# A change to a kernel

A Trainium2 kernel in raw Bass. Each change is traced through the code before it is run; then its result is given, and at the end why.

## The inputs

From the reference program:

~~~python
D_MODEL = 1024
BATCH = 1
SEQ = 512
DEPTH = 1
HG_HEADS = 4
HG_KDIM = 128
HG_VDIM = 128
HG_WIDTH = HG_HEADS * HG_KDIM
HG_CHUNK = 64
ATT_GROUPS = ((128, 1), (512, 4), (2048, 16))
ATT_HEADS_PER_GROUP = 4
ATT_HEAD_DIM = 128
N_ATT_HEADS = ATT_HEADS_PER_GROUP * len(ATT_GROUPS)
ATT_QKV_WIDTH = N_ATT_HEADS * ATT_HEAD_DIM
ATT_WIDTH = ATT_HEADS_PER_GROUP * ATT_HEAD_DIM
ATT_BLOCK = 128
ALIBI_MAX = 8.0
COL_WIDTHS = (HG_WIDTH, HG_WIDTH, HG_HEADS * HG_VDIM, HG_HEADS * HG_VDIM,
              ATT_QKV_WIDTH, ATT_QKV_WIDTH, ATT_QKV_WIDTH, D_MODEL, D_MODEL)
IN_COLS = sum(COL_WIDTHS)
D_FF = 2816
CONV_W = 3
N_MOD = 6
EPS = 1e-6
kernel_name = "hybrid_hgrn2_dilated_attn_convffn_adaln"
_drawn_inputs = setup_inputs
def setup_inputs(seed: int = 0) -> dict:
    key = jax.random.key(seed)
    ks = jax.random.split(key, 18)
    nrm = jax.random.normal
    f32 = jnp.float32
    D = D_MODEL
    return {
        "x": nrm(ks[0], (BATCH, SEQ, D), f32),
        "c": nrm(ks[1], (BATCH, D), f32),
        "w_ada": nrm(ks[2], (DEPTH, D, N_MOD * D), f32) * (0.5 * D ** -0.5),
        "b_ada": nrm(ks[3], (DEPTH, N_MOD * D), f32) * 0.01,
        "g_norm_mix": 1.0 + 0.02 * nrm(ks[4], (DEPTH, D), f32),
        "w_in": nrm(ks[5], (DEPTH, D, IN_COLS), f32) * D ** -0.5,
        "lb_logits": 0.1 * nrm(ks[6], (DEPTH + 1, HG_WIDTH), f32),
        "g_hg_norm": 1.0 + 0.02 * nrm(ks[7], (DEPTH, HG_HEADS, HG_VDIM), f32),
        "w_branch_a": nrm(ks[8], (DEPTH, HG_HEADS * HG_VDIM, D), f32) * (HG_HEADS * HG_VDIM) ** -0.5,
        "w_branch_b": nrm(ks[9], (DEPTH, ATT_WIDTH, D), f32) * ATT_WIDTH ** -0.5,
        "w_out": nrm(ks[10], (DEPTH, D, D), f32) * D ** -0.5,
        "g_norm_ffn": 1.0 + 0.02 * nrm(ks[11], (DEPTH, D), f32),
        "w_up": nrm(ks[12], (DEPTH, D, 2 * D_FF), f32) * D ** -0.5,
        "conv_w": nrm(ks[13], (DEPTH, CONV_W, D_FF), f32) * CONV_W ** -0.5,
        "conv_b": 0.01 * nrm(ks[14], (DEPTH, D_FF), f32),
        "w_down": nrm(ks[15], (DEPTH, D_FF, D), f32) * D_FF ** -0.5,
        "g_final": 1.0 + 0.02 * nrm(ks[16], (D,), f32),
    }
def setup_inputs(seed=0):
    import zlib
    import numpy as np
    out = dict(_drawn_inputs(seed))
    spreads = {}
    factors = {'b_ada': 3.143,
     'g_norm_mix': 4.412,
     'lb_logits': 8.0,
     'g_hg_norm': 7.074,
     'g_norm_ffn': 13.767,
     'conv_b': 39.059,
     'g_final': 8.287}
    for name, (base, spread) in spreads.items():
        noise = np.random.default_rng([zlib.crc32(name.encode()), seed]).standard_normal(out[name].shape)
        drawn = base * np.exp(spread * noise) if base else spread * noise
        out[name] = __import__('jax').numpy.asarray(drawn.astype(out[name].dtype))
    for name, factor in factors.items():
        out[name] = (out[name] * factor).astype(out[name].dtype)
    return out
~~~

## The kernel

This version passes the check below. Parts that the changes do not touch are left out, as marked.

~~~python
from contextlib import ExitStack
import numpy as np
import concourse.bass as bass
from concourse import mybir
F32 = mybir.dt.float32
F32R = mybir.dt.float32r
I8 = mybir.dt.int8
ALU = mybir.AluOpType
ACT = mybir.ActivationFunctionType
AX_X = mybir.AxisListType.X
P = 128
D = 1024
S = 512
KT = D // P
TT = S // P
# ... lines 16 to 23 left out
D_FF = 2816
FT = D_FF // P
EPS = 1e-6
# ... lines 27 to 37 left out
U_OUT = U_B + 2
U_UP = U_OUT + 4
# ... lines 40 to 66 left out
def plan_banks():
    uses, table, turn = [0] * 8, {}, {"gemm": 0, "small": 0, "start": 0, "fourth": 0, "turn": 0}
    def use(name, pool):
# ... lines 70 to 73 left out
        table[name] = (b, uses[b])
# ... lines 75 to 86 left out
    for u in range(U_UP):
        if u >= 2:
            for t in range(tiles_of(u)):
                use(("g", u, t), "gemm")
        for name in small_products(u):
            use(name, "small")
    for half in range(2):
# ... lines 94 to 100 stand in the diff
        table[("y", b // 2, b % 2)] = (b, uses[b])
    return table
def tiles_of(u):
    if U_PAIR <= u < U_HG:
        p, what = divmod(u - U_PAIR, 3)
        return 4 if what == 2 and pair(p)[2] == 1 else 2
    if U_HI <= u < U_PAIR or U_A <= u < U_UP:
# ... lines 108 to 146 left out
BANKS = plan_banks()
# ... lines 148 to 155 left out
def layer_kernel(nc, x, c, w_ada, b_ada, g_norm_mix, w_in, lb_logits, g_hg_norm, w_branch_a, w_branch_b, w_out,
                 g_norm_ffn, w_up, conv_w, conv_b, w_down, g_final, out):
    with ExitStack() as ctx:
# ... lines 159 to 161 left out
        raw = [at(f"w_raw{i}", 120 + 8 * i, [P, 2048]) for i in range(2)]
        whi = [at(f"w_hi{i}", 136 + 8 * i, [P, 2048], F32R) for i in range(2)]
        wlo = [at(f"w_lo{i}", 152 + 8 * i, [P, 2048], F32R) for i in range(2)]
# ... lines 165 to 167 left out
        h_hi = at("h_hi", 168, [P, KT, S], F32R)
        h_lo = at("h_lo", 184, [P, KT, S], F32R)
# ... lines 170 to 209 left out
        x1 = at("x1", 48, [P, TT, D])
        g1_row = at("g1_row", 72, [P, D])
        g2_row = at("g2_row", 112, [P, D])
        gf_row = at("gf_row", 108, [P, D])
# ... lines 214 to 217 left out
        conv = at("conv", 44, [P, 2, S])
        gelu = at("gelu", 116, [P, 2, S])
        xg = at("xg", 168, [P, TT, D])
        squares = at("squares", 184, [P, TT, D])
# ... lines 222 to 227 left out
        def small(name, cols, rows=P, dt=F32):
# ... lines 229 to 252 left out
        ssq = small("ssq", 12)
        ssp = small("ssp", 16)
        mean3 = small("mean3", 4)
        rstd = small("rstd", 12)
# ... lines 257 to 261 left out
        mhalf = small("mhalf", 4)
# ... lines 263 to 265 left out
        bank = [ctx.enter_context(nc.psum_tensor(f"bank{i}", [P, 512], F32)) for i in range(8)]
        def sem(name):
            return ctx.enter_context(nc.semaphore(name))
        full = [sem(f"bank_full{b}") for b in range(8)]
        free = [sem(f"bank_free{b}") for b in range(8)]
        raw_in = [sem(f"raw_in{i}") for i in range(2)]
        hi_done = sem("hi_done")
        share_in = [sem(f"share_in{j}") for j in range(KT // 2)]
        hi_share, lo_share = sem("hi_share"), sem("lo_share")
        lo_done = sem("lo_done")
# ... lines 276 to 286 left out
        gf_in = sem("gf_in")
# ... lines 288 to 294 left out
        sq_done = sem("sq_done")
        rstd_done = sem("rstd_done")
# ... lines 297 to 299 left out
        h2_lo_done = [[sem(f"h2_lo_{eng}_half{half}") for eng in ("dve", "pool")] for half in range(2)]
# ... lines 301 to 312 left out
        nmax_done, prob_done = sem("nmax_done"), sem("prob_done")
        pick_done = sem("pick_done")
        mdiff_done, wexp_done, crow_done = sem("mdiff_done"), sem("wexp_done"), sem("crow_done")
        ybfull_done, ybhi_done, yblo_done = sem("ybfull_done"), sem("ybhi_done"), sem("yblo_done")
        mfull_done, mhi_done, mlo_done = sem("mfull_done"), sem("mhi_done"), sem("mlo_done")
# ... lines 318 to 325 stand in the diff
            if n:
                eng.wait_ge(free[b], n)
            return bank[b]
        def filled(ins, name):
            ins.then_inc(full[BANKS[name][0]], 1)
        def ready(eng, name):
            b, n = BANKS[name]
            eng.wait_ge(full[b], n + 1)
            return bank[b]
        def release(ins, name):
            ins.then_inc(free[BANKS[name][0]], 1)
        def evacuated(eng, name):
            b, n = BANKS[name]
            eng.wait_ge(free[b], n + 1)
        def scaled_before(n):
            return START_ADA.index(n) * (KT - MOD_KTS)
        def h_part(k):
            return h_tmp[:, k % 4, :]
        HALF = [slice(0, S // 2), slice(S // 2, S)]
# ... lines 345 to 351 stand in the diff
            eng.wait_ge(h2_lo_done[half][h2_low_engine(half, k)], h2_low_count(half, k))
        def cols_of(w, c0):
            return w[0][:, bass.ds(c0, 256)].rearrange("(k p) c -> p k c", p=P)
        def unit_source(u):
            if u < U_PAIR:
# ... lines 357 to 369 left out
        out_tok = out[0].rearrange("(t p) d -> p t d", p=P)
        block = ctx.enter_context(nc.Block())
        @block.sync
        def _(sp):
            def rows(dst, r0, src, n):
                sp.dma_start(dst[r0:r0 + n, :], src).then_inc(vec_in, 16)
            def load_unit(u, src, slot):
                sp.wait_ge(hi_done, u - 1)
                sp.wait_ge(lo_done, u - 1)
                width = src.shape[2]
                sp.dma_start(raw[slot][:, :].rearrange("p (k c) -> p k c", c=width), src).then_inc(raw_in[slot], 16)
            sp.dma_start(c_rows[:, :], c.rearrange("b (k p) -> (b k) p", p=P)).then_inc(c_in, 16)
            for step, n in START:
                if step == "x":
                    for t in range(TT):
                        sp.dma_start(x_in[:, t, :], x_tok[:, t, :]).then_inc(x_in_s[t], 16)
# ... lines 386 to 393 left out
                if step == "ada":
                    sp.dma_start(ada[n][:, :, :], cols_of(w_ada, 256 * n)).then_inc(ada_in[n], 16)
                if step == "share":
                    for u in range(2):
                        sp.dma_start(raw[u][:, 512 * n:512 * n + 512].rearrange("p (k c) -> p k c", c=256),
                                     unit_source(u)[:, 2 * n:2 * n + 2, :]).then_inc(share_in[n], 16)
                if step == "unit":
                    sp.wait_ge(part_done, 5)
                    sp.dma_start(raw[2][:, :].rearrange("p (k c) -> p k c", c=256), unit_source(n)).then_inc(raw_in[0], 16)
            for u in range(U_UP):
                if u == U_B + 2:
                    ready(sp, ("g", U_B - 1, 3))
                    sp.wait_ge(yblo_done, HEADS)
                    sp.dma_start(x1[:, :, :], x_tok).then_inc(x_again, 16)
                    sp.dma_start(gf_row[:, :], g_final.rearrange("(a d) -> a d", a=1).broadcast_to([P, D])).then_inc(gf_in, 16)
                if u >= 3:
                    load_unit(u, unit_source(u), u % 2)
                if u == MOD_SLOT:
                    ready(sp, ("o", HEADS - 1))
                for n in MOD_UNITS.get(u, ()):
                    if n >= MOD_FIRST + 2:
                        sp.wait_ge(part_done, n - 1)
                    sp.dma_start(ada2[n % 2][:, :, :], cols_of(w_ada, 256 * n)).then_inc(ada2_in[n % 2], 16)
            with sp.Fori(0, FT // 2) as i:
                load_unit(2 * i + U_UP, cols_of(w_up, i * 256), 0)
                load_unit(2 * i + U_UP + 1, cols_of(w_up, i * 256 + D_FF), 1)
            def down_rows(i):
                return w_down[0][bass.ds(i * 256, 256), :].rearrange("(k p) c -> p k c", p=P)
            with sp.Fori(0, FT // 4) as i:
# ... lines 423 to 436 stand in the diff
            def link(ins):
                n_chain[0] += 1
                ins.then_inc(pchain, 1)
                pool.wait_ge(pchain, n_chain[0])
            def select(t, pattern, base, mult, op=ALU.is_ge, fill=0.0):
                link(pool.affine_select(out=t, in_=t, compare_op=op, fill=fill, base=base, pattern=pattern,
                                        channel_multiplier=mult))
            link(pool.memset(ident[:, :], 0.0))
            select(ident[:, :], [[-1, P]], 0, 1, ALU.not_equal, 1.0)
            link(pool.memset(ones[:, :], 1.0))
            link(pool.memset(mhalf[:, :], -0.5))
            pool.memset(epsc[:, :], EPS).then_inc(consts, 1)
            def inverse_root(first, n):
                cols = slice(first, first + n)
                link(pool.tensor_scalar(rstd[:, cols], ssq[:, cols], 1.0 / D, EPS, ALU.mult, ALU.add))
                pool.tensor_tensor(rstd[:, cols], rstd[:, cols], mhalf[:, 0:n], ALU.pow).then_inc(rstd_done, 1)
            def build_distances():
                link(pool.memset(diag[:, :], 1.0))
                select(diag[:, :].rearrange("p (a t) -> p a t", a=4), [[0, 4], [1, P]], 0, -1, ALU.is_equal)
                for dist, n in ((dist0, 2), (dist1, 1)):
                    link(pool.iota(dist[:, :], [[-1, n * P]], base=(n - 1) * P, channel_multiplier=1,
# ... lines 458 to 462 left out
            def build_masks(levels):
                for j in levels:
# ... lines 465 to 467 left out
                    link(pool.memset(masks[:, j, :], 1.0))
# ... lines 469 to 472 left out
            def low_h(k):
                pool.wait_ge(h_hi_done, k + 1)
                pool.tensor_tensor(h_lo[:, k, :], h_part(k), h_hi[:, k, :].bitcast(F32),
                                   ALU.subtract).then_inc(h_lo_done[1], 1)
            def low_h2(half, k):
                pool.wait_ge(h2_hi_done, half * KT + k + 1)
                pool.tensor_tensor(h_lo[:, k, HALF[half]], h2_part(half, k), h_hi[:, k, HALF[half]].bitcast(F32),
                                   ALU.subtract).then_inc(h2_lo_done[half][1], 1)
            def root2(t):
                pool.wait_ge(ssq_done, t + 1)
                pool.tensor_tensor(rstd[:, TT + t:TT + t + 1], ssq[:, TT + t:TT + t + 1], mhalf[:, 0:1],
# ... lines 484 to 491 stand in the diff
                    for k in range(MOD_KTS + 1, KT):
                        pool.wait_ge(scaled_done, scaled_before(n) + k - MOD_KTS + 1)
                        ins = pool.tensor_tensor(unit[:, MOD_KTS, :], unit[:, MOD_KTS, :], unit[:, k, :], ALU.add)
                        if k < KT - 1:
                            link(ins)
                    ins.then_inc(rest_done, 1)
                if step == "x":
                    pool.wait_ge(sq_done, TT)
                    inverse_root(0, TT)
                if step == "share":
                    for u in range(2):
                        cols = slice(512 * n, 512 * n + 512)
                        if n < KT // 2 - 1:
                            pool.wait_ge(hi_share, 2 * n + u + 1)
                        else:
                            pool.wait_ge(hi_done, u + 1)
                        pool.tensor_tensor(wlo[u][:, cols], raw[u][:, cols], whi[u][:, cols].bitcast(F32),
                                           ALU.subtract).then_inc(lo_share if n < KT // 2 - 1 else lo_done, 1)
                if step == "h":
                    low_h(2 * n + 1)
            low_part(2, 2)
            build_distances()
            for u, levels in ((3, (0,)), (4, (1, 2)), (5, (3, 4, 5))):
                low_part(u, u % 2)
                build_masks(levels)
            with pool.Fori(0, U_UP // 2 - 3) as i:
                low_part(2 * i + 6, 0)
                low_part(2 * i + 7, 1)
            low_part(U_UP, 0)
# ... lines 521 to 551 stand in the diff
                bufs = slot if bufs is None else bufs
                act.wait_ge(raw_in[slot], landed - 16)
                act.activation(whi[bufs][:, :], raw[bufs][:, :], ACT.Copy).then_inc(hi_done, 1)
            def unit_high(u):
                if u > U_DOWN + 1:
                    act.wait_ge(down_used, u - 1 - U_DOWN)
                elif u == 2:
                    act.wait_ge(part_done, 4)
                elif u > 2:
# ... lines 561 to 564 left out
            def first_h(j):
                act.wait_ge(mod1_done, j + 1)
                for k in (2 * j, 2 * j + 1):
# ... lines 568 to 570 left out
                    release(act.activation(h_part(k), b[:, :], ACT.Identity, scale=a1[:, k:k + 1],
                                           bias=mod[:, k:k + 1]), ("xT", 0, k))
                for k in (2 * j, 2 * j + 1):
                    evacuated(act, ("xT", 0, k))
                    act.activation(h_hi[:, k, :], h_part(k), ACT.Copy).then_inc(h_hi_done, 1)
# ... lines 576 to 578 left out
            for step, n in START:
# ... lines 580 to 584 left out
                if step == "x":
                    for t in range(TT):
                        act.wait_ge(x_in_s[t], 16)
                        act.activation(squares[:, t, :], x_in[:, t, :], ACT.Square,
                                       accum_out=ssq[:, t:t + 1]).then_inc(sq_done, 1)
                if step == "xn":
                    act.wait_ge(rstd_done, 1)
                    for t in range(TT // 2):
                        act.activation(xn_in[:, t, :], x_in[:, t, :], ACT.Copy, scale=rstd[:, t:t + 1]).then_inc(xn_done[0], 1)
                if step == "share":
# ... lines 595 to 598 left out
                    for u in range(2):
                        cols = slice(512 * n, 512 * n + 512)
                        act.activation(whi[u][:, cols], raw[u][:, cols],
                                       ACT.Copy).then_inc(hi_share if n < KT // 2 - 1 else hi_done, 1)
# ... lines 603 to 670 left out
            def softmax_exp(p):
                g, h0, _ = pair(p)
                for hh in range(2):
                    act.wait_ge(nmax_done, 2 * p + hh + 1)
                    at_ = 0
                    for q in range(TT):
                        n = sum(b[0] == q for b in blocks_of(p)) * P
                        col = (g * TT + q) * HEADS + h0 + hh
# ... lines 679 to 697 left out
            def evacuate(u):
# ... lines 699 to 709 left out
                elif U_PAIR <= u < U_HG:
# ... lines 711 to 719 left out
                elif U_HG <= u < U_GA:
# ... lines 721 to 730 left out
                elif U_GA <= u < U_A:
# ... lines 732 to 737 left out
                elif U_B <= u < U_OUT:
# ... lines 739 to 742 left out
                        act.wait_ge(mfull_done, f + 1)
                        act.activation(m_hi[:, f, :], sgb[:, f, :], ACT.Copy).then_inc(mhi_done, 1)
                elif u >= U_OUT:
                    v = u - U_OUT
                    for t in range(TT):
# ... lines 748 to 754 stand in the diff
                                       ACT.Square, accum_out=ssp[:, 4 * t + v:4 * t + v + 1]).then_inc(ssp_done, 1)
            def xn_again(t, cols):
                act.wait_ge(rstd_done, 2 + t)
                act.activation(xn_ffn[:, t, cols], x1[:, t, cols], ACT.Copy,
                               scale=rstd[:, TT + t:TT + t + 1]).then_inc(xn2_done[t], 1)
            def high_h2(half, k):
                j = k // 2
                b, n = BANKS["xT2", half, j]
                if k % 2:
                    evacuated(act, ("xT2", half, k // 2))
                else:
                    act.wait_ge(h2_tmp_done, half * KT // 2 + k // 2 + 1)
                act.activation(h_hi[:, k, HALF[half]], h2_part(half, k), ACT.Copy).then_inc(h2_hi_done, 1)
            for u in range(U_UP):
                if u >= 2:
# ... lines 770 to 815 stand in the diff
                return pe.matmul(o, lhsT, rhs, start=start, stop=stop, **kw)
            def transpose(o, i):
                return pe.transpose(o, i, ident[0:i.shape[0], 0:i.shape[0]])
            pe.wait_ge(consts, 1)
            pe.wait_ge(c_in, 16)
# ... lines 821 to 826 left out
            def modulation(b, col, n, sums):
                pe.wait_ge(part_done, n + 1)
                for t in range(2):
                    ins = mm(b[:, col + t:col + t + 1], sums[:, t * P:(t + 1) * P], ones[:, 0:1])
# ... lines 831 to 839 left out
            def unit_parts(u, slot, width):
                pe.wait_ge(lo_done, u + 1)
                return [w[slot][:, :].rearrange("p (k c) -> p k c", c=width) for w in (whi, wlo)]
            def three_passes(o, lhs, rhs, k, last_k, start=None, skip=False):
                for i, (a, bb) in enumerate(((0, 0), (0, 1), (1, 0))):
                    ins = mm(o, lhs[a], rhs[bb], start=(k == 0 and i == 0) if start is None else start and i == 0,
                             stop=k == last_k and i == 2, skip_group_check=skip)
# ... lines 847 to 851 left out
            def token_tile(o, parts, acts, tokens, kts=range(KT)):
                for k in kts:
                    if acts[0] is m_hi:
# ... lines 855 to 898 left out
            def scores(p):
                for hh in range(2):
                    for j in range(score_banks(p)):
# ... lines 902 to 906 left out
                        col = 0
# ... lines 908 to 911 left out
            def small(u):
# ... lines 913 to 947 left out
                if u == SLOT_O:
# ... lines 949 to 953 left out
                    for h in range(HEADS):
                        b = claim(pe, ("o", h))
                        for t in range(TT):
                            tok = slice(t * P, (t + 1) * P)
                            mm(b[:, tok], hv[:, t, h * P:(h + 1) * P], scT[:, h, tok], start=t == 0, stop=False,
                               skip_group_check=True)
# ... lines 960 to 970 left out
                for p in range(PAIRS):
# ... lines 972 to 986 left out
                    if u == s + 1:
                        for hh in range(2):
# ... lines 989 to 991 left out
                            for n in range(n_blocks):
                                j, col = block_bank(p, n)
# ... lines 994 to 996 left out
                    if u == s + 2:
# ... lines 998 to 1003 left out
                        for hh in range(2):
# ... lines 1005 to 1008 left out
                            for n, (q, k) in enumerate(blocks):
                                first = n == 0 or blocks[n - 1][0] != q
                                last = n == len(blocks) - 1 or blocks[n + 1][0] != q
# ... lines 1012 to 1014 left out
                if u in (SLOT_STAT, SLOT_STAT + 1):
                    name, src = (("mT", nmax), ("sT", ssum))[u - SLOT_STAT]
                    for g in range(NG):
                        b = claim(pe, (name, g))
                        for q in range(TT):
                            col = (g * TT + q) * HEADS
# ... lines 1021 to 1040 left out
                if u in MOD_UNITS:
                    b = claim(pe, ("mod2", u))
                    for i, n in enumerate(MOD_UNITS[u]):
                        ins = modulation(b, 2 * i, n, part2[n % 4])
                    filled(ins, ("mod2", u))
            def growing_products(j, u):
                if j < KT // 2 - 1:
                    pe.wait_ge(lo_share, 2 * j + u + 1)
                else:
                    pe.wait_ge(lo_done, u + 1)
                parts = [w[u][:, :].rearrange("p (k c) -> p k c", c=256) for w in (whi, wlo)]
                for t in range(2):
                    b = claim(pe, ("g", u, t)) if j == 0 else bank[BANKS["g", u, t][0]]
                    for k in (2 * j, 2 * j + 1):
                        if t == 0:
                            pe.wait_ge(h_lo_done[k % 2], k // 2 + 1)
                        ins = three_passes(b[:, :], [w[:, k, t * P:(t + 1) * P] for w in parts],
                                           [a[:, k, :] for a in (h_hi, h_lo)], k, KT - 1, skip=True)
# ... lines 1059 to 1076 left out
            for u in range(U_UP):
# ... lines 1078 to 1080 left out
            def two_banks(name):
                return [BANKS[f"{name}{t}"] for t in range(2)]
            def up_step(bks, parts, k, cols, last):
                for t, (bk, _) in enumerate(bks):
                    ins = three_passes(bank[bk][:, cols], [a[:, k, t * P:(t + 1) * P] for a in parts],
                                       [a[:, k, cols] for a in (h_hi, h_lo)], k, KT - 1, skip=True)
                    if k == KT - 1 and last:
                        ins.then_inc(full[bk], 1)
            def up_tiles(name, half, i):
                parts = unit_parts(2 * i + U_UP + half, half, 256)
                for bk, n in two_banks(name):
# ... lines 1092 to 1097 stand in the diff
            for half in range(2):
                for k in range(KT):
                    h2_low_wait(pe, half, k)
# ... lines 1101 to 1110 stand in the diff
                pe.wait_ge(alo_done, 2 * i + 2)
                for t in range(TT):
                    tok = slice(t * P, (t + 1) * P)
                    for half in range(2):
                        if i == 0:
                            claim(pe, ("y", t, half))
                        for kk in range(2):
                            k = 2 * i + kk
                            ins = three_passes(bank[2 * t + half][:, :], [a[:, k, tok] for a in (act_hi, act_lo)],
                                               [w[:, kk, half * 512:half * 512 + 512] for w in parts], k, FT - 1)
                        if i == FT // 2 - 1:
                            filled(ins, ("y", t, half))
                if i < FT // 2 - 1:
                    ins.then_inc(down_used, 1)
        @block.vector
        def _(dve):
            n_chain = [0]
            def link(ins):
                n_chain[0] += 1
                ins.then_inc(dchain, 1)
                dve.wait_ge(dchain, n_chain[0])
            tt, ts, stt = dve.tensor_tensor, dve.tensor_scalar, dve.scalar_tensor_tensor
# ... lines 1133 to 1138 left out
            def partial_sums(unit, sums, kts=KT, rest=0):
                for k in range(kts):
                    dst = sums if k % 2 == 0 else unit[:, 1, :]
                    sc = csilu[:, k:k + 1]
                    if k >= 2:
                        dve.wait_ge(part_chain[k % 2], n_part[k % 2])
                        ins = stt(dst, unit[:, k, :], sc, dst, ALU.mult, ALU.add)
                    else:
                        ins = ts(dst, unit[:, k, :], sc, None, ALU.mult)
# ... lines 1148 to 1151 left out
                ins = tt(sums, sums, unit[:, 1, :], ALU.add)
                if rest:
                    link(ins)
                    dve.wait_ge(rest_done, rest)
                    ins = tt(sums, sums, unit[:, kts, :], ALU.add)
                ins.then_inc(part_done, 1)
            def low_h(k):
                dve.wait_ge(h_hi_done, k + 1)
                tt(h_lo[:, k, :], h_part(k), h_hi[:, k, :].bitcast(F32), ALU.subtract).then_inc(h_lo_done[k % 2], 1)
            def low_h2(half, k):
                dve.wait_ge(h2_hi_done, half * KT + k + 1)
                tt(h_lo[:, k, HALF[half]], h2_part(half, k), h_hi[:, k, HALF[half]].bitcast(F32),
                   ALU.subtract).then_inc(h2_lo_done[half][0], 1)
            for j in range(KT // 2):
                for i in range(2):
# ... lines 1167 to 1173 left out
                    elif i == 0:
                        dve.wait_ge(rstd_done, 1)
                        for t in range(TT // 2, TT):
                            dve.wait_ge(x_in_s[t], 16)
                            ts(xn_in[:, t, :], x_in[:, t, :], rstd[:, t:t + 1], None, ALU.mult).then_inc(xn_done[1], 1)
                if j == 0:
# ... lines 1180 to 1182 left out
                    tt(lbd[:, :], vec[:, LB:LB + 4], vec[:, LB + 4:LB + 8], ALU.subtract).then_inc(lbd_done, 1)
                b = ready(dve, ("mod1", j))
                cols, scales = slice(2 * j, 2 * j + 2), slice(KT + 2 * j, KT + 2 * j + 2)
# ... lines 1186 to 1203 left out
            def small_results(u):
# ... lines 1205 to 1211 left out
                if u - 1 in MOD_UNITS:
                    units = MOD_UNITS[u - 1]
                    b = ready(dve, ("mod2", u - 1))
                    cols = slice(2 * units[0], 2 * units[-1] + 2)
                    release(tt(mod[:, cols], b[:, 0:2 * len(units)], vec[:, cols], ALU.add), ("mod2", u - 1))
                if u == max(MOD_UNITS) + 1:
# ... lines 1218 to 1221 left out
                    ts(gp[:, 8:16], mod[:, 40:48], 1.0, None, ALU.add).then_inc(gp_done, 1)
# ... lines 1223 to 1230 left out
                if u == SLOT_KDT:
# ... lines 1232 to 1235 left out
                    tt(dc, pc[:, :, CHUNK - 1:CHUNK].broadcast_to([P, HEADS * NCHUNK, CHUNK]), pc, ALU.subtract).then_inc(kdif_done, 1)
# ... lines 1237 to 1291 left out
            def level_factors(j):
# ... lines 1293 to 1300 left out
                tt(v["d"][:, :, 0, :], total, v["p"][:, :, 0, :], ALU.subtract).then_inc(d1_done, 1)
# ... lines 1302 to 1304 left out
                tt(v["p"][:, :, 1, :], v["p"][:, :, 1, :], total, ALU.add).then_inc(p_done, 1)
            def states(chunks):
                for c in chunks:
# ... lines 1308 to 1312 left out
                    else:
                        src = st_a[:, c - 1, :] if c < 5 else st_b[:, c - 5, :]
                        for h in range(HEADS):
                            cols = slice(h * P, (h + 1) * P)
# ... lines 1317 to 1320 left out
            def softmax_max(p):
# ... lines 1322 to 1324 left out
                for hh in range(2):
# ... lines 1326 to 1351 left out
                    cols = slice(g * TT * HEADS + h0 + hh, (g + 1) * TT * HEADS, HEADS)
                    ts(nmax[:, cols], mx[:, 4 * hh:4 * hh + 4], -SCALE, None, ALU.mult).then_inc(nmax_done, 1)
            def group_weights():
# ... lines 1355 to 1372 left out
                tt(wg_lo[:, :, :], m_row[:, :, :], wg_hi[:, :, :].bitcast(F32), ALU.subtract).then_inc(crow_done, 1)
            def merge_groups(h):
# ... lines 1375 to 1380 left out
                tt(og[:, 0, h, :], og[:, 0, h, :], og[:, 2, h, :], ALU.add).then_inc(ybfull_done, 1)
                dve.wait_ge(ybhi_done, h + 1)
                tt(yb_lo[:, h, :], og[:, 0, h, :], yb_hi[:, h, :].bitcast(F32), ALU.subtract).then_inc(yblo_done, 1)
            def evacuate(u):
# ... lines 1385 to 1390 left out
                elif u < U_HI:
                    for t in range(2):
# ... lines 1393 to 1395 left out
                        ts(hk[:, h, :], hp[:, h, :], -1.0, 1.0, ALU.mult, ALU.add).then_inc(f_done, 1)
# ... lines 1397 to 1420 left out
                elif u < U_GA:
# ... lines 1422 to 1428 left out
                    for t in range(2):
                        h = 2 * (u - U_HG) + t
                        dve.wait_ge(yahi_done, h + 1)
                        tt(ya_lo[:, h, :], yh[:, h, :], ya_hi[:, h, :].bitcast(F32), ALU.subtract).then_inc(yalo_done, 1)
# ... lines 1433 to 1441 left out
                elif U_B <= u < U_OUT:
                    for t in range(4):
# ... lines 1444 to 1447 left out
                        tt(sgb[:, f, :], sgb[:, f, :], sga[:, f, :], ALU.add).then_inc(mfull_done, 1)
                        dve.wait_ge(mhi_done, f + 1)
                        tt(m_lo[:, f, :], sgb[:, f, :], m_hi[:, f, :].bitcast(F32), ALU.subtract).then_inc(mlo_done, 1)
                elif u >= U_OUT:
# ... lines 1452 to 1455 left out
                    if u == U_UP - 1:
                        last_tiles()
                    else:
                        for t in range(TT):
                            residual(u, t)
            def residual(u, t):
                cols = slice(256 * (u - U_OUT), 256 * (u - U_OUT) + 256)
                b = ready(dve, ("g", u, t))
                link(tt(b[:, 0:256], b[:, 0:256], g1_row[:, cols], ALU.mult))
                release(tt(x1[:, t, cols], x1[:, t, cols], b[:, 0:256], ALU.add), ("g", u, t))
            def mean_square(t):
                dve.wait_ge(ssp_done, 3 * TT + t + 1)
                stt(ssq[:, TT + t:TT + t + 1], ssp[:, 4 * t + 3:4 * t + 4], 1.0 / D, mean3[:, t:t + 1], ALU.mult,
                    ALU.add).then_inc(ssq_done, 1)
            def xn_again(t, cols):
                dve.wait_ge(rstd_done, 2 + t)
                ts(xn_ffn[:, t, cols], x1[:, t, cols], rstd[:, TT + t:TT + t + 1], None, ALU.mult).then_inc(xn2_done[t], 1)
            def last_tiles():
                u = U_UP - 1
                dve.wait_ge(ssp_done, 3 * TT)
                link(dve.tensor_reduce(mean3[:, :], ssp[:, :].rearrange("p (t v) -> p t v", v=4)[:, :, 0:3], AX_X, ALU.add))
                link(ts(mean3[:, :], mean3[:, :], 1.0 / D, EPS, ALU.mult, ALU.add))
                residual(u, 0)
                residual(u, 1)
                mean_square(0)
                mean_square(1)
                xn_again(1, slice(0, D))
                residual(u, 2)
                mean_square(2)
# ... lines 1485 to 1509 stand in the diff
                for n in MOD_UNITS.get(u, ()):
                    dve.wait_ge(ada2_in[n % 2], 16 * ((n - MOD_FIRST) // 2 + 1))
                    if n >= MOD_FIRST + 4:
                        ready(dve, ("mod2", max(v for v in MOD_UNITS if MOD_UNITS[v][0] <= n - 4)))
                    partial_sums(ada2[n % 2], part2[n % 4][:, :])
                evacuate(u)
                if u == SLOT_SS + 1:
                    for h in range(HEADS):
                        dve.wait_ge(rs_done, h + 1)
                        stt(yh[:, h, :], o_sb[:, h, :], vec[:, G_HG + h:G_HG + h + 1], o_rs[:, h, :], ALU.mult, ALU.mult)
            CW = convc[:, :]
# ... lines 1521 to 1533 stand in the diff
                    dve.wait_ge(gelu_done, 2 * i + t + 1)
                    tt(gelu[:, t, :], gelu[:, t, :], bank[bk][:, :], ALU.mult).then_inc(free[bk], 1)
                for t in range(2):
                    dve.wait_ge(ahi_done, 2 * i + t + 1)
                    hi = act_hi[:, bass.ds(2 * i + t, 1), :].rearrange("p a s -> p (a s)")
                    lo = act_lo[:, bass.ds(2 * i + t, 1), :].rearrange("p a s -> p (a s)")
                    tt(lo, gelu[:, t, :], hi.bitcast(F32), ALU.subtract).then_inc(alo_done, 1)
# ... lines 1541 to 1557 stand in the diff
_OUT = ((1, 512, 1024), "float32")
def kernel(**inputs):
    import concourse.bacc as _bacc
    from concourse.bass_utils import run_bass_kernel_spmd as _run
    nc = _bacc.Bacc("TRN2", target_bir_lowering=False, num_devices=1)
# ... lines 1563 to 1572 left out
~~~

## The check

Each version is built for the chip and then run in the instruction-level simulator with its race detector on. The run must end, and the outputs must be finite and agree with the reference within bounds. A version can fail by a data race, a semaphore race, a deadlock, NaN or inf, wrong values, a read of memory that it has not written, or a refusal by the build. The simulator fills memory that was never written with NaN and refuses most reads of bytes that still belong to an earlier tile.

## Change 1, to the kernel above

~~~diff
--- before.py
+++ after.py
@@ -94,7 +94,8 @@
         for j in range(KT // 2):
             use(("xT2", half, j), "turn")
     base = list(uses)
-    for i, name in enumerate(("gate0", "gate1", "val0", "val1")):
+    last = table["g", U_UP - 1, 3][0]
+    for name, i in zip(("gate0", "gate1", "val0", "val1"), [b for b in range(3) if b != last] + [last, 3]):
         table[name] = (i, base[i])
         uses[i] += FT // 2
     for b in range(8):
@@ -318,8 +319,9 @@
         gp_done = sem("gp_done")
         conv0_done, tap_done, gelu_done, ahi_done, alo_done = (
             sem("conv0_done"), sem("tap_done"), sem("gelu_done"), sem("ahi_done"), sem("alo_done"))
-        xg_done, xg_last = sem("xg_done"), sem("xg_last")
-        y_last = [sem("y_last_tile_2"), sem("y_last_half_0"), sem("y_last_half_1")]
+        xg_done = sem("xg_done")
+        mean_last = sem("mean_last")
+        y_last = [sem(f"y_tile{t}_half{half}") for t in (TT - 2, TT - 1) for half in range(2)]
         x2_done, y_done, out_done = sem("x2_done"), sem("y_done"), sem("out_done")
         def claim(eng, name):
             b, n = BANKS[name]
@@ -345,7 +347,7 @@
         def h2_part(half, k):
             return h_tmp2[k // 2 % 2][:, k % 2, HALF[half]]
         def h2_low_engine(half, k):
-            return 1 if k % 2 and (half, k) != (1, 1) else 0
+            return k % 2
         def h2_low_count(half, k):
             return sum(h2_low_engine(half, j) == h2_low_engine(half, k) for j in range(k + 1))
         def h2_low_wait(eng, half, k):
@@ -423,14 +425,14 @@
                 load_unit(2 * i + U_DOWN, down_rows(2 * i), 0)
                 load_unit(2 * i + U_DOWN + 1, down_rows(2 * i + 1), 1)
             load_unit(N_UNITS - 1, down_rows(FT // 2 - 1), 0)
-            pieces = [(t, slice(0, D)) for t in range(TT - 1)] + [(TT - 1, slice(512 * i, 512 * i + 512)) for i in range(2)]
-            for i, (t, cols) in enumerate(pieces):
-                if t < TT - 2:
-                    sp.wait_ge(y_done, t + 1)
-                else:
-                    sp.wait_ge(y_last[i - (TT - 2)], 1)
+            for t in range(TT - 2):
+                sp.wait_ge(y_done, t + 1)
+                sp.dma_start(out_tok[:, t, :], x1[:, t, :]).then_inc(out_done, 16)
+            for t, half in ((TT - 2, 1), (TT - 1, 0), (TT - 1, 1), (TT - 2, 0)):
+                cols = slice(512 * half, 512 * half + 512)
+                sp.wait_ge(y_last[2 * (t - TT + 2) + half], 1)
                 sp.dma_start(out_tok[:, t, cols], x1[:, t, cols]).then_inc(out_done, 16)
-            sp.wait_ge(out_done, 16 * (TT + 1))
+            sp.wait_ge(out_done, 16 * (TT + 2))
         @block.gpsimd
         def _(pool):
             n_chain = [0]
@@ -484,8 +486,11 @@
                                    ALU.pow).then_inc(rstd_done, 1)
             def low_part(u, slot):
                 pool.wait_ge(hi_done, u + 1)
-                pool.tensor_tensor(wlo[slot][:, :], raw[slot][:, :], whi[slot][:, :].bitcast(F32),
-                                   ALU.subtract).then_inc(lo_done, 1)
+                for i in range(4):
+                    cols = slice(512 * i, 512 * i + 512)
+                    ins = pool.tensor_tensor(wlo[slot][:, cols], raw[slot][:, cols], whi[slot][:, cols].bitcast(F32),
+                                             ALU.subtract)
+                ins.then_inc(lo_done, 1)
             for step, n in START:
                 if step == "ada":
                     unit = ada[n]
@@ -521,31 +526,34 @@
             for t in range(TT - 1):
                 root2(t)
             low_h2(0, 1)
-            low_h2(0, 3)
             root2(TT - 1)
-            low_h2(0, 5)
-            low_h2(0, 7)
-            pool.wait_ge(hi_done, U_UP + 2)
-            for i in range(4):
-                cols = slice(512 * i, 512 * i + 512)
-                ins = pool.tensor_tensor(wlo[1][:, cols], raw[1][:, cols], whi[1][:, cols].bitcast(F32), ALU.subtract)
-            ins.then_inc(lo_done, 1)
             for k in range(3, KT, 2):
+                low_h2(0, k)
+            for k in range(1, KT, 2):
                 low_h2(1, k)
+            low_part(U_UP + 1, 1)
             with pool.Fori(0, (N_UNITS - U_UP) // 2 - 1) as i:
                 low_part(2 * i + U_UP + 2, 0)
                 low_part(2 * i + U_UP + 3, 1)
             low_part(N_UNITS - 1, 0)
-            for t in range(TT):
-                if t < TT - 2:
-                    if t == 0:
-                        pool.wait_ge(gf_in, 16)
-                    pool.wait_ge(x2_done, 2 * t + 2)
-                    pool.tensor_tensor(xg[:, t, :], x1[:, t, :], gf_row[:, :], ALU.mult).then_inc(xg_done, 1)
+            pool.wait_ge(gf_in, 16)
+            def final_weight(t, cols):
+                pool.wait_ge(x2_done, 2 * t + (2 if cols.stop == D else 1))
+                pool.tensor_tensor(xg[:, t, cols], x1[:, t, cols], gf_row[:, cols], ALU.mult).then_inc(xg_done, 1)
+            def last_root(t):
+                col = 2 * TT + t
+                pool.wait_ge(mean_last, t - (TT - 2) + 1)
+                pool.tensor_tensor(rstd[:, col:col + 1], ssq[:, col:col + 1], mhalf[:, 0:1], ALU.pow).then_inc(rstd_done, 1)
+            for t in range(TT - 2):
+                final_weight(t, slice(0, D))
                 pool.wait_ge(sq_done, TT + 2 * t + 2)
                 col = 2 * TT + t
                 link(pool.tensor_tensor(ssq[:, col:col + 1], ssp[:, 2 * t:2 * t + 1], ssp[:, 2 * t + 1:2 * t + 2], ALU.add))
                 inverse_root(col, 1)
+            final_weight(TT - 2, slice(512, D))
+            last_root(TT - 2)
+            final_weight(TT - 1, slice(0, 512))
+            last_root(TT - 1)
         @block.scalar
         def _(act):
             def high_part(slot, landed, bufs=None):
@@ -748,7 +756,7 @@
                         if u == U_UP - 1 and t == 2:
                             xn_again(0, slice(0, D))
                         if u == U_UP - 1 and t == TT - 1:
-                            for k in range(KT // 2):
+                            for k in range(2):
                                 high_h2(0, k)
                         evacuated(act, ("g", u, t))
                         act.activation(xn_ffn[:, t, 256 * v:256 * v + 256], x1[:, t, 256 * v:256 * v + 256],
@@ -770,46 +778,55 @@
                     unit_high(u + 1)
                 small_results(u)
                 evacuate(u)
-            for k in range(KT // 2, KT):
+            for k in range(2, 6):
                 high_h2(0, k)
             xn_again(TT - 1, slice(512, D))
+            for k in range(6, KT):
+                high_h2(0, k)
             high_part(1, 8 * (U_UP + 2))
             for k in range(KT):
                 high_h2(1, k)
             CW = convc[:, :]
             with act.Fori(0, FT // 2) as i:
                 for t in range(2):
-                    act.wait_ge(full[t], BANKS[f"gate{t}"][1] + 1 + i)
-                    act.activation(conv[:, t, :], bank[t][:, :], ACT.Identity,
+                    bk, n = BANKS[f"gate{t}"]
+                    act.wait_ge(full[bk], i + (n + 1))
+                    act.activation(conv[:, t, :], bank[bk][:, :], ACT.Identity,
                                    scale=CW[:, bass.ds(2 * i + (2 * FT + t), 1)],
                                    bias=CW[:, bass.ds(2 * i + (3 * FT + t), 1)]).then_inc(conv0_done, 1)
                 high_part(0, 8 * (U_UP + 4) + 16 * i)
                 for t in range(2):
-                    act.wait_ge(free[t], BANKS[f"gate{t}"][1] + 1 + i)
+                    bk, n = BANKS[f"gate{t}"]
+                    act.wait_ge(free[bk], i + (n + 1))
                     act.activation(gelu[:, t, :], conv[:, t, :], ACT.Gelu_apprx_tanh).then_inc(gelu_done, 1)
                 for t in range(2):
-                    act.wait_ge(free[2 + t], BANKS[f"val{t}"][1] + 1 + i)
+                    bk, n = BANKS[f"val{t}"]
+                    act.wait_ge(free[bk], i + (n + 1))
                     act.activation(act_hi[:, bass.ds(2 * i + t, 1), :].rearrange("p a s -> p (a s)"), gelu[:, t, :],
                                    ACT.Copy).then_inc(ahi_done, 1)
                 high_part(1, 8 * (U_UP + 4) + 16 * i)
             for u in range(U_DOWN + 2, N_UNITS):
                 unit_high(u)
             def scaled_out(t, cols, landed):
-                act.wait_ge(rstd_done, 2 + TT + t)
+                act.wait_ge(xg_done, t + 1)
                 act.activation(x1[:, t, cols], xg[:, t, cols], ACT.Copy,
                                scale=rstd[:, 2 * TT + t:2 * TT + t + 1]).then_inc(landed, 1)
+            def square(t, half):
+                act.wait_ge(x2_done, 2 * t + half + 1)
+                cols = slice(512 * half, 512 * half + 512)
+                act.activation(squares[:, t, cols], x1[:, t, cols], ACT.Square,
+                               accum_out=ssp[:, 2 * t + half:2 * t + half + 1]).then_inc(sq_done, 1)
             for t in range(TT):
-                for half in range(2):
-                    act.wait_ge(x2_done, 2 * t + half + 1)
-                    cols = slice(512 * half, 512 * half + 512)
-                    act.activation(squares[:, t, cols], x1[:, t, cols], ACT.Square,
-                                   accum_out=ssp[:, 2 * t + half:2 * t + half + 1]).then_inc(sq_done, 1)
+                square(t, 0)
+                if t == TT - 1:
+                    act.wait_ge(rstd_done, 2 + TT + t - 1)
+                    scaled_out(t - 1, slice(512, D), y_last[1])
+                square(t, 1)
                 if 0 < t < TT - 1:
-                    act.wait_ge(xg_done, t)
+                    act.wait_ge(rstd_done, 2 + TT + t - 1)
                     scaled_out(t - 1, slice(0, D), y_done)
-            act.wait_ge(xg_last, 1)
-            for half in range(2):
-                scaled_out(TT - 1, slice(512 * half, 512 * half + 512), y_last[half + 1])
+            act.wait_ge(rstd_done, 2 + TT + TT - 1)
+            scaled_out(TT - 1, slice(0, 512), y_last[2])
         @block.tensor
         def _(pe):
             def mm(o, lhsT, rhs, start=True, stop=True, **kw):
@@ -1092,6 +1109,22 @@
                     pe.wait_ge(free[bk], i + n)
                 for k in range(KT):
                     up_step(two_banks(name), parts, k, slice(0, S), True)
+            def first_values():
+                hi, lo = (w[1][:, :].rearrange("p (k c) -> p k c", c=256) for w in (whi, wlo))
+                pe.wait_ge(hi_done, U_UP + 2)
+                for bk, n in two_banks("val"):
+                    pe.wait_ge(free[bk], n)
+                for k in range(KT):
+                    for t, (bk, _) in enumerate(two_banks("val")):
+                        for a in (h_hi, h_lo):
+                            mm(bank[bk][:, :], hi[:, k, t * P:(t + 1) * P], a[:, k, :], k == 0 and a is h_hi, False,
+                               skip_group_check=True)
+                pe.wait_ge(lo_done, U_UP + 2)
+                for t, (bk, _) in enumerate(two_banks("val")):
+                    for k in range(KT):
+                        ins = mm(bank[bk][:, :], lo[:, k, t * P:(t + 1) * P], h_hi[:, k, :], False, k == KT - 1,
+                                 skip_group_check=True)
+                    ins.then_inc(full[bk], 1)
             parts = unit_parts(U_UP, 0, 256)
             for bk, n in two_banks("gate"):
                 pe.wait_ge(free[bk], n)
@@ -1101,10 +1134,10 @@
                     up_step(two_banks("gate"), parts, k, HALF[half], half == 1)
                     if half == 0 and k == 5:
                         turned(1)
+            first_values()
             with pe.Fori(0, FT // 2 - 1) as i:
-                up_tiles("val", 1, i)
                 up_tiles("gate", 0, i + 1)
-            up_tiles("val", 1, FT // 2 - 1)
+                up_tiles("val", 1, i + 1)
             for i in range(FT // 2):
                 u = U_DOWN + i
                 parts = unit_parts(u, u % 2, 1024)
@@ -1485,25 +1518,22 @@
                 for k in range(2):
                     make_h2(0, k)
                 low_h2(0, 0)
-                xn_again(2, slice(0, D))
+                residual(u, TT - 1)
                 for k in range(2, 4):
                     make_h2(0, k)
+                mean_square(TT - 1)
                 low_h2(0, 2)
-                residual(u, TT - 1)
+                xn_again(2, slice(0, D))
                 for k in range(4, 6):
                     make_h2(0, k)
-                mean_square(TT - 1)
                 low_h2(0, 4)
+                xn_again(TT - 1, slice(0, 512))
                 for k in range(6, KT):
                     make_h2(0, k)
                 low_h2(0, 6)
-                xn_again(TT - 1, slice(0, 512))
                 for k in range(KT):
                     make_h2(1, k)
-                    if k == 1:
-                        low_h2(1, 0)
-                        low_h2(1, 1)
-                    elif k % 2:
+                    if k % 2:
                         low_h2(1, k - 1)
             for u in range(U_UP):
                 small_results(u)
@@ -1521,13 +1551,14 @@
             with dve.Fori(0, FT // 2) as i:
                 for t in range(2):
                     dve.wait_ge(conv0_done, 2 * i + t + 1)
+                    bk = BANKS[f"gate{t}"][0]
                     tt_ = conv[:, t, 1:S]
-                    stt(tt_, bank[t][:, 0:S - 1], CW[:, bass.ds(2 * i + (FT + t), 1)], tt_, ALU.mult,
+                    stt(tt_, bank[bk][:, 0:S - 1], CW[:, bass.ds(2 * i + (FT + t), 1)], tt_, ALU.mult,
                         ALU.add).then_inc(tap_done, 1)
                     dve.wait_ge(tap_done, 2 * i + t + 1)
                     tt_ = conv[:, t, 2:S]
-                    stt(tt_, bank[t][:, 0:S - 2], CW[:, bass.ds(2 * i + t, 1)], tt_, ALU.mult,
-                        ALU.add).then_inc(free[t], 1)
+                    stt(tt_, bank[bk][:, 0:S - 2], CW[:, bass.ds(2 * i + t, 1)], tt_, ALU.mult,
+                        ALU.add).then_inc(free[bk], 1)
                 for t in range(2):
                     bk, n = BANKS[f"val{t}"]
                     dve.wait_ge(full[bk], i + (n + 1))
@@ -1541,17 +1572,29 @@
             dve.wait_ge(gf_in, 16)
             for i in range(2):
                 evacuated(dve, ("row", 1, i))
+            def mean(t):
+                col = 2 * TT + t
+                dve.wait_ge(sq_done, TT + 2 * t + 1)
+                link(ts(ssq[:, col:col + 1], ssp[:, 2 * t:2 * t + 1], 1.0 / D, EPS, ALU.mult, ALU.add))
+                dve.wait_ge(sq_done, TT + 2 * t + 2)
+                stt(ssq[:, col:col + 1], ssp[:, 2 * t + 1:2 * t + 2], 1.0 / D, ssq[:, col:col + 1], ALU.mult,
+                    ALU.add).then_inc(mean_last, 1)
             for t in range(TT):
                 for half in range(2):
                     cols = slice(512 * half, 512 * half + 512)
                     b = ready(dve, ("y", t, half))
-                    link(tt(gelu[:, half, :], b[:, :], g2_row[:, cols], ALU.mult))
-                    tt(x1[:, t, cols], x1[:, t, cols], gelu[:, half, :], ALU.add).then_inc(x2_done, 1)
+                    link(tt(b[:, :], b[:, :], g2_row[:, cols], ALU.mult))
+                    tt(x1[:, t, cols], x1[:, t, cols], b[:, :], ALU.add).then_inc(x2_done, 1)
+                    if t == TT - 1 and not half:
+                        mean(TT - 2)
+            t, cols = TT - 1, slice(512, D)
+            mean(t)
             dve.wait_ge(x2_done, 2 * TT)
-            tt(xg[:, TT - 1, :], x1[:, TT - 1, :], gf_row[:, :], ALU.mult).then_inc(xg_last, 1)
-            t = TT - 2
             dve.wait_ge(rstd_done, 2 + TT + t)
-            stt(x1[:, t, :], x1[:, t, :], rstd[:, 2 * TT + t:2 * TT + t + 1], gf_row[:, :], ALU.mult,
+            stt(x1[:, t, cols], x1[:, t, cols], rstd[:, 2 * TT + t:2 * TT + t + 1], gf_row[:, cols], ALU.mult,
+                ALU.mult).then_inc(y_last[3], 1)
+            t, cols = TT - 2, slice(0, 512)
+            stt(x1[:, t, cols], x1[:, t, cols], rstd[:, 2 * TT + t:2 * TT + t + 1], gf_row[:, cols], ALU.mult,
                 ALU.mult).then_inc(y_last[0], 1)
 _INS = ["x", "c", "w_ada", "b_ada", "g_norm_mix", "w_in", "lb_logits", "g_hg_norm", "w_branch_a", "w_branch_b",
         "w_out", "g_norm_ffn", "w_up", "conv_w", "conv_b", "w_down", "g_final"]
~~~

### Trace

1. Hunks in order.
- plan_banks: gate0, gate1, val0, val1 get banks from a list built on `last`, the bank of ("g", U_UP-1, 3).
- Semaphores: `xg_last` goes, `mean_last` comes, `y_last` becomes four.
- `h2_low_engine`: k % 2, so (1,1) moves from DVE to Pool.
- SP tail: six output DMAs instead of five.
- Pool: `low_part` in four pieces; low_h2, low_part and tail orders; `last_root`, `final_weight`.
- ACT: fewer high_h2 before the last residual; bank numbers from BANKS in the loop; tail reordered.
- PE: `first_values`; loop rotated to gate, val.
- DVE: last residual earlier; low_h2 for half 1; bank numbers; `mean`; y product left in PSUM; two half-row final scalings.

2. Bank list. For last = 0 the list is [1, 2, 0, 3]; for 1, [0, 2, 1, 3]; for 2, [0, 1, 2, 3]; for 3, [0, 1, 2, 3, 3], cut by zip to four; above 3, [0, 1, 2, last, 3]. Four distinct banks in each case, with `table[name] = (i, base[i])` and `uses[i] += FT // 2` agreeing. The y entries are read from `uses` afterwards. Could a gate now sit in a bank that the half 1 transposes use? Then `pe.wait_ge(free[bk], n)` would count releases that PE causes only later, at `turned(1)`. The banks of pool "turn" are in lines left out. The shape of the new list keeps bank 3 for val1 and draws both gates from 0 to 2, but it does not settle this. It stays a small open risk.

3. Every user of those banks. ACT waits `full[bk]` at `i + (n + 1)` and reads `bank[bk]`; DVE taps read `bank[bk]` and increment `free[bk]`; ACT's gelu waits `free[bk]` at n+1+i; the val side already used BANKS. PE's `two_banks` also uses BANKS. No literal bank index 0 to 3 is left in the printed part of the loop. DVE touches the gate bank only after conv0_done, so ACT and DVE never meet in one bank.

4. PE order. Before: gate 0, then (val i, gate i+1), then the last val. After: gate 0, val 0 in `first_values`, then gate i+1, val i+1 for i = 0 to FT//2-2 = 9, so the last pair is 10. The sequence is the same and nothing is skipped or doubled.

5. `first_values` sums. Per bank: k=0 with h_hi has start True, all others False; hi·h_hi, hi·h_lo for eight k, then lo·h_hi for eight k, stop at the last. The same three products as `three_passes`, in a different order, 512 columns, one bank. The two banks differ, so neither start clears the other's bits. Operands are the same F32R tensors as elsewhere.

6. Its waits. `hi_done >= U_UP + 2` means that ACT has written unit U_UP+1 into whi[1]. h_hi and h_lo were fully awaited by `h2_low_wait` over both halves. `lo_done >= U_UP + 2` comes from Pool's `low_part(U_UP + 1, 1)`. May whi[1] be overwritten early? The next `high_part(1, ...)` follows ACT's wait on the val banks' free, after DVE read them, after PE's last increment of full. Closed.

7. `low_part` in four pieces, increment on the fourth. Per the Trainium skill's GPSIMD page each core starts its share of the next instruction after finishing its share of this one, and completion needs all eight cores. So the fourth's completion covers the first three. No piece reads another's output. 4 × 512 = 2048 covers the slot.

8. h2 low parts. Engine k % 2: DVE 0,2,4,6, Pool 1,3,5,7, counts 1 to 4 for each half. Pool issues (0,1), root2(3), (0,3),(0,5),(0,7), then (1,1),(1,3),(1,5),(1,7). DVE issues `low_h2(1, k - 1)` at odd k: 0,2,4,6. All sixteen appear once, and counts match per-engine order.

9. Deadlock around the last residual. DVE: make (0,0),(0,1), low (0,0), residual 3, make 2,3, mean_square 3, low (0,2), xn 2, make 4,5, low (0,4), xn 3, make 6,7, low (0,6). ACT: high 0,1, then `evacuated` of g tile 3, square, high 2 to 5, xn 3, high 6,7. low (0,0) needs high 0: issued before ACT's wait. mean_square 3 needs ssp_done 16, which ACT gives after residual 3. Pool's root2(3) needs ssq_done 4; then (0,3) follows, needed on DVE when h_tmp2[1] is reused by make 7. No cycle among these three.

10. With PE: residual 3 needs g tile 3, and it now precedes make 2,3. If `turned(0)` were issued before that tile and had to wait for make 2,3 to free a bank, there would be a cycle. PE's placement of `turned(0)` and the size of the turn pool are left out; nothing printed shows such a wait. `turned(1)` waits for xn of tiles 2 and 3; both precede make 6 on DVE and high 6 on ACT, and none of these needs PE's gate k = 6.

11. Half 1: make (1,4) and (1,5) reuse slot 0 and need low (1,0) by DVE and (1,1) by Pool. Pool reaches (1,1) after (0,7), before the wait in low_part. ACT's high (1,0) follows `high_part(1, ...)`, whose load needs counts U_UP only. Closed.

12. Tail counts. sq_done: 4, then (0,0)=5 … (2,0)=9, (2,1)=10, (3,0)=11, (3,1)=12; `mean(2)` waits 9 and 10, `mean(3)` 11 and 12. rstd_done: 1, +4 = 5, tiles 0 and 1 make 6 and 7, `last_root` 8 and 9. ACT waits 6, 7, 8, 9 for tiles 0 to 3; DVE waits 9. xg_done: tile 0 → 1, tile 1 → 2, tile 2 upper half → 3, tile 3 lower half → 4, against `t + 1`. x2_done: `final_weight` waits 2, 4, 6, 7.

13. Could the tail lock? DVE does x2 = 7, then mean(2), which needs ACT square (2,1), itself needing x2 = 6. mean_last 1 → Pool rstd 8 → ACT scaled_out(2), square (3,1) at x2 = 8, sq 12 → mean(3) → rstd 9. Pool's final_weight of tile 3 needs only x2 = 7. It runs through.

14. x1 overwrites. scaled_out(2, 512:) follows Pool's read (xg_done 3) and ACT's own square, through rstd 8. scaled_out(3, :512) follows xg_done 4 and rstd 9. DVE's two stt follow sq_done 12, x2_done 8 and rstd 9; Pool reads neither half, and rstd columns 10 and 11 are both written. xg lies over h_hi; x2_done implies that the up products are over.

15. In-place `tt(b[:, :], b[:, :], g2_row...)` has one PSUM input and one SBUF input, and writes fp32. The add follows `link`. Each y bank is finished in PE by `ready`, and other y matmuls use other banks. ssq has 12 columns, the highest used is 11; `mean` is chained by `link`.

16. Output. `y_last` order is (2,0),(2,1),(3,0),(3,1); SP indexes 2(t-2)+half: 1, 2, 3, 0. ACT increments 1 and 2, DVE 3 and 0, with matching halves. out_done: 2 + 4 DMAs, 96 = 16 × 6. No use of `xg_last` is printed; one more semaphore in total.

17. Weighing. No printed line shows a fault. The riskiest new access is PE's read of whi[1] before its low part exists, closed by `pe.wait_ge(hi_done, U_UP + 2)` and the val-bank wait ahead of the next `high_part(1, ...)`. What remains is a possible deadlock over unseen turn banks. The forecast is a pass.

Verdict before the run: it passes the check (chance of passing: 83 in 100).

### Result

The version passed the check. It also gave the right result on a Trainium2 chip.

## Why change 1 passed

A near version deadlocked:

~~~text
DeadlockException: Deadlock detected!
simulate(): machine quiescent with 7 timeline(s) still parked — deadlock:
  The program has branches, so an instruction said to be still to come may never run.
  Core 0: DVE is stuck at I-7248 (TensorScalarPtr, kernel.py:1594): rstd_done (Sem160) is 9 and must be >= 10. Everything found on this core that adds to it has run; PL I-683 (TensorTensor, kernel.py:546) is the last in program order.
  Core 0: ACT is stuck at I-1399 (EventSemaphore, just before kernel.py:812): rstd_done (Sem160) is 9 and must be >= 10. Everything found on this core that adds to it has run; PL I-683 (TensorTensor, kernel.py:546) is the last in program order.
[cut]
~~~

From that version to this one:

~~~diff
--- before.py
+++ after.py
@@ -826,5 +826,5 @@
                     act.wait_ge(rstd_done, 2 + TT + t - 1)
                     scaled_out(t - 1, slice(0, D), y_done)
-            act.wait_ge(rstd_done, 2 + TT + TT)
+            act.wait_ge(rstd_done, 2 + TT + TT - 1)
             scaled_out(TT - 1, slice(0, 512), y_last[2])
         @block.tensor
@@ -1591,5 +1591,5 @@
             mean(t)
             dve.wait_ge(x2_done, 2 * TT)
-            dve.wait_ge(rstd_done, 2 + TT + t + 1)
+            dve.wait_ge(rstd_done, 2 + TT + t)
             stt(x1[:, t, cols], x1[:, t, cols], rstd[:, 2 * TT + t:2 * TT + t + 1], gf_row[:, cols], ALU.mult,
                 ALU.mult).then_inc(y_last[3], 1)
~~~

The tail is where a count could most easily have gone wrong, because the change moves the last two increments of `rstd_done` from `inverse_root` to `last_root` and rewrites the waits on them. All of them come from Pool: `inverse_root(0, TT)` gives 1, four `root2` calls give 5, `inverse_root` for tiles 0 and 1 gives 7, and `last_root(TT - 2)` and `last_root(TT - 1)` give 8 and 9.

Nine is therefore the final value. The passing lines ask for exactly that: `act.wait_ge(rstd_done, 2 + TT + TT - 1)` is 9, and DVE's `2 + TT + t` with t = TT - 1 is 9. Nine is also enough, since the ninth increment is the root of tile 3, the last one that either engine reads.

The near version wrote `2 + TT + TT` and `2 + TT + t + 1`, both 10. Its message shows DVE and ACT parked with "rstd_done (Sem160) is 9 and must be >= 10", and Pool's last increment already run.

The rule comes from the code and the message: a wait above the total of all increments never ends. The chains before the tail's end also close: `mean(TT - 2)` needs only squares that ACT issues before its wait for 8.

The trace in hindsight. The forecast was right. Step 12 decided it: it recounts `rstd_done` as 1, 5, 6, 7, 8, 9 and sets ACT's 6, 7, 8, 9 and DVE's 9 against it; step 13 shows that the chain to 9 runs through.

Step 2 is false in "keeps bank 3 for val1": by its own list, for `last` above 3 val1 takes `last`, and bank 3 is cut off by `zip`. Step 3 is false in "the val side already used BANKS" as far as ACT goes: the removed line waits on the literal `free[2 + t]` and takes only its count from `BANKS`; the val side of DVE did use `BANKS`.

Steps 2 and 10 left the turn banks and the placing of `turned(0)` open, since those lines are left out; step 10's account of what `turned(1)` waits for is likewise unprinted. The pass shows no deadlock there in the simulator, and the chip run gave the right result.

To carry over. When a change moves or splits the increments of a semaphore shared by several engines, add up every increment in program order and compare the final total with each last wait on it; here one too many in the wait parks both readers.
